# A change to a kernel

A Trainium2 kernel in raw Bass. Each change is traced through the code before it is run; then its result is given, and at the end why.

## The inputs

From the reference program:

~~~python
D_MODEL = 1024
BATCH = 1
SEQ = 256
DEPTH = 2
GRID_W = 64
CTX_LEN = 256
N_MIXERS = 3
MIX_CONV = 0
MIX_ATTN = 1
MIX_MLSTM = 2
NORM_EPS = 1e-6
FFN_HIDDEN = 2816
CONV_WIDTH = 3
ATTN_HEAD_DIM = 128
ATTN_Q_HEADS = D_MODEL // ATTN_HEAD_DIM
ATTN_KV_HEADS = 2
ATTN_GROUP = ATTN_Q_HEADS // ATTN_KV_HEADS
ATTN_Q_DIM = ATTN_Q_HEADS * ATTN_HEAD_DIM
ATTN_KV_DIM = ATTN_KV_HEADS * ATTN_HEAD_DIM
ATTN_QKV_DIM = ATTN_Q_DIM + 2 * ATTN_KV_DIM
Q_BLOCK = 128
ROPE_THETA = 10000.0
MLSTM_HEADS = 4
MLSTM_DV = D_MODEL // MLSTM_HEADS
MLSTM_DK = MLSTM_DV // 2
MLSTM_CHUNK = 64
MLSTM_KD = MLSTM_HEADS * MLSTM_DK
MLSTM_N_GATES = 4 * MLSTM_HEADS
MLSTM_KVG_DIM = MLSTM_KD + D_MODEL + MLSTM_N_GATES
MLSTM_IN_DIM = MLSTM_KVG_DIM + MLSTM_KD + D_MODEL
N_MEM = 256
D_MIX = D_MODEL
SB_HEADS = 8
SB_HEAD_DIM = (D_MIX // 2) // SB_HEADS
SB_WIDTH = SB_HEADS * SB_HEAD_DIM
SB_BLOCK = 128
RET_HEADS = 4
RET_HEAD_DIM = (D_MIX // 2) // RET_HEADS
RET_WIDTH = RET_HEADS * RET_HEAD_DIM
def setup_inputs(seed=0):
    out = dict(first_inputs(seed))
    for name, value in second_inputs(seed + 1).items():
        if name != "x":
            out[name + "_2"] = value
    return out
def setup_inputs(seed=0):
    import zlib
    import numpy as np
    out = dict(_drawn_inputs(seed))
    spreads = {}
    factors = {'attn_q_g': 6.551,
     'attn_k_g': 6.704,
     'mix_norm_2': 3.548,
     'sb_norm_2': 4.801,
     'ret_norm_2': 5.603,
     'xa_norm_2': 8.0,
     'mem_norm_2': 7.642,
     'peer_norm_2': 8.139,
     'final_norm_2': 32.161}
    for name, (base, spread) in spreads.items():
        noise = np.random.default_rng([zlib.crc32(name.encode()), seed]).standard_normal(out[name].shape)
        drawn = base * np.exp(spread * noise) if base else spread * noise
        out[name] = jnp.asarray(drawn.astype(out[name].dtype))
    for name, factor in factors.items():
        out[name] = (out[name] * factor).astype(out[name].dtype)
    return out
~~~

## The kernel

This version passes the check below. Parts that the changes do not touch are left out, as marked.

~~~python
from contextlib import ExitStack, contextmanager
import numpy as np
P = 128
D = 1024
KD = D // P
TOK = 256
F = 2816
KF = F // P
SLOTS = 4
MOD_UNITS = 144
MOD_TILE = [3, 0, 4, 5, 1, 6, 2, 7]
MOD_BY_PE, MOD_BY_DVE = (1, 4, 6), (0, 2, 3, 5, 7)
# ... lines 13 to 15 left out
UNIT = 1024
UNITS_1 = 4 * (2 * KF + 2 * KD * 2) + 24 + 8 + 12 + 8
UNITS_ROUTED = 28 + 8 + 8 + 16 + 8 + 16 + 4
UNITS_2 = UNITS_ROUTED + 2 * 128
# ... lines 20 to 24 left out
SBH, SBD = 8, 64
RH = 4
XH = 4
PH, PK, NK = 8, 16, 128
SPAN = 384
CTX, LAT = slice(0, TOK), slice(TOK, 2 * TOK)
ROUTING, SPREAD, TRIP = NK // 4, 4, 12
GROUPS = TOK // SPREAD
TRIPS, TRIP_GROUPS = (NK - ROUTING) // TRIP, TRIP * 2 // 3
# ... lines 34 to 40 stand in the diff
UNITS_H = 28
CONSTS = ["ident", "ones", "iota", "zeros"]
CONST_COLS = P * len(CONSTS) + 1
MIX_CONSTS = ["ones64", "tri", "causal", "turn_ret"]
MIX_COLS = P * len(MIX_CONSTS) + 2 * TOK + RH * SPAN
# ... lines 46 to 69 stand in the diff
def tile_out(c):
    return c + 1 + 2 * sum(c >= tiles.stop for tiles in QUERY_TILES)
def scores_out(u, s):
    return query_tiles(u).stop + 2 * u + s + 1
# ... lines 74 to 87 left out
def repeat(eng, trips, tallies, per):
    start = {t.name: t.n for t in tallies}
    with eng.Fori(0, trips) as i:
        for t in tallies:
            if per.get(t.name):
                t.loops.append((i, per[t.name]))
        yield i
        went = {t.name: t.n - start[t.name] for t in tallies if t.n != start[t.name]}
        wanted = {name: per.get(name) for name in went}
        assert went == wanted, (went, wanted)
    for t in tallies:
        if per.get(t.name):
            t.loops.pop()
            t.n = start[t.name] + trips * per[t.name]
def two_blocks(nc, io):
# ... lines 103 to 107 left out
    with ctx:
        def sb(name, cols, dt=f32):
# ... lines 110 to 121 left out
        vecs2 = sb("vecs2", VEC2_COLS)
        layer_vecs = sb("layer_vecs", LAYER_VECS)
        stats = sb("stats", 64)
# ... lines 125 to 127 left out
        roots_of, inverse_of, query_scale, key_scale, row_scale = rms[:, 0:4], rms[:, 4:8], rms[:, 8:10], rms[:, 10:12], rms[:, 12:14]
# ... lines 129 to 136 left out
            def take(self, name, cols, dt=f32, **dims):
                start, self.at = self.at, self.at + cols
                assert self.at <= self.end, (name, self.at - self.end)
                tile = nc.alloc_sbuf_tensor_at(name, [P, cols], dt, offset=region + 4 * start)[:, :]
                if dims:
                    (k, n), = dims.items()
                    tile = tile.rearrange(f"p ({k} t) -> p {k} t", **{k: n})
                return tile
# ... lines 145 to 151 left out
        def arena(first=0):
            return Area(arena_at + first, arena_cols - first)
# ... lines 154 to 191 left out
        x2 = area.take("x2", KD * TOK, k=KD)
        h2 = area.take("h2", KD * TOK, k=KD)
# ... lines 194 to 237 left out
        best_p = area.take("best_p", TOK, u32)
        half_u = area.take("half_u", 2 * TOK, u32, a=2)
        area.at += 2 * TOK
# ... lines 241 to 246 stand in the diff
        hot_area_rows = Area(0, HOT)
        hot_rows = hot_area_rows.take("hot_rows", 3 * SPREAD * P, f32r).rearrange("p (c q n) -> p c q n", c=3, q=SPREAD)
        hot_gated = hot_area_rows.take("hot_gated", 4 * SPREAD * P, f32r)\
# ... lines 250 to 271 left out
        after = P * len(MIX_CONSTS)
# ... lines 273 to 275 left out
        ident, ones = const("ident"), const("ones")
        ps_pairs = [ctx.enter_context(nc.psum_tensor(f"bank{n}", [P, 1024], f32)) for n in range(4)]
        ps = [ps_pairs[n // 2][:, n % 2 * 512:(n % 2 + 1) * 512] for n in range(8)]
# ... lines 279 to 291 left out
        def mod_col(layer, sub, kind, tile, stream, n=1):
# ... lines 293 to 301 left out
        raw_full = [sem(f"raw_full{s}") for s in range(SLOTS)]
        unit_used = sem("unit_used")
        for name in [
# ... lines 305 to 317 left out
            "key_scale", "tile_high", "tile_low",
# ... lines 319 to 325 left out
            "score_ready", "max_ready", "exp_ready", "prob_ready", "flipped", "flip_copied", "pv_ready", "o_copied",
            "z_ready", "z_copied", "soft_ready", "stick_in", "stick_summed", "stick_arg", "stick_exp", "broken", "broken_o",
            "ret_scored", "ret_decayed", "ret_o",
            "mixed_ready", "mean_ready", "centred",
            "best_ready", "gate_exp", "choice_ready", "choice_flipped", "picked_ready",
            "rows_ready", "hot_ready", "spread", "spread_kept", "spread_copied",
# ... lines 332 to 338 stand in the diff
        def tallies():
            return {n: Tally(n) for n in S}
        block = ctx.enter_context(nc.Block())
        @block.sync
        def _(sp):
            unit = Tally("unit_used")
            def issue(src, cols=UNIT):
                n = unit.n
                if n >= SLOTS:
                    sp.wait_ge(S["low_ready"], unit.value(1 - SLOTS))
                sp.dma_start(raw[:, n % SLOTS * UNIT:n % SLOTS * UNIT + cols], src).then_inc(raw_full[n % SLOTS], 16)
                unit.next()
            def stream(src, count, first=0):
                start = 0
                while unit.n < SLOTS and start < count:
                    issue(src[first + start])
                    start += 1
                trips = (count - start) // 8
                if trips:
                    with repeat(sp, trips, [unit], {"unit_used": 8}) as i:
                        for s in range(8):
                            issue(src[first + (i * 8 + (start + s))])
                for n in range(start + 8 * trips, count):
                    issue(src[first + n])
# ... lines 363 to 368 left out
            def mod_load(s, unit):
                sp.dma_start(mod_raw[:, s * UNIT:(s + 1) * UNIT], io["mod_w"][unit]).then_inc(mod_full[s], 16)
            sp.dma_start(vecs, io["vecs"]).then_inc(cond_loaded, 16)
            sp.dma_start(cond_row, io["cond_rows"]).then_inc(cond_loaded, 16)
            for s in range(8):
                mod_load(s, s)
            sp.dma_start(consts[:, :], io["consts"]).then_inc(x_loaded, 16)
            sp.dma_start(x1[:, :, CTX], io["ctx"]).then_inc(x_loaded, 16)
            sp.dma_start(x1[:, :, LAT], io["x"]).then_inc(x_loaded, 16)
            by_pe, by_dve = Tally("mod_used_pe"), Tally("mod_used_dve")
            by_dve.n = JUNK + len(MOD_BY_DVE)
            for s in range(8):
                if s in MOD_BY_PE:
                    sp.wait_ge(S["mod_used_pe"], by_pe.next())
                else:
                    sp.wait_ge(S["mod_used_dve"], by_dve.next())
# ... lines 385 to 387 left out
            sp.dma_start(vecs2[:, :], io["vecs2"]).then_inc(loaded, 16)
            sp.dma_start(tables_a, io["tables_a"]).then_inc(loaded, 16)
            for n in range(4):
# ... lines 391 to 393 left out
                if n == 3:
                    stream(io["qkv"], 12)
                    stream(io["attn_o"], 8)
                for half in range(2):
                    begun = SLOTS if n == half == 0 else 0
# ... lines 399 to 405 stand in the diff
                stream(io["xa_q"], 8, layer * 8)
                stream(io["xa_o"], 8, layer * 8)
                for u in range(4):
                    for c in query_tiles(u):
                        issue(io["peer_q"][layer * 16 + c])
                    issue(io["keys"][layer * 4 + u], 512)
                stream(io["experts"], NK, layer * 256)
                def acts_load(pair, slot, stored=1):
                    if stored:
                        sp.wait_ge(S[f"spilled{slot}"], spilled[slot].next(16 * stored))
                    sp.dma_start(acts_in[:, 2 * slot:2 * slot + 2, :], acts_dram[pair]).then_inc(S[f"acts_back{slot}"], 16)
# ... lines 417 to 420 left out
                sp.wait_ge(S["weighted"], weighted.next(2))
                acts_load(2, 0, 0)
                with repeat(sp, NK // 4 - 2, [unit, *spilled], {"unit_used": 4, "spilled0": 16, "spilled1": 16}) as i:
                    for n in range(4):
                        issue(io["experts"][i * 4 + (layer * 256 + (NK + 8 + n))])
                        if n % 2:
                            acts_load(i * 2 + (3 + n // 2), 1 - n // 2)
                sp.wait_ge(S["weighted"], weighted.next(NK - 6))
# ... lines 429 to 438 stand in the diff
            T = tallies()
            all_t = list(T.values())
            def low_part(slot):
                col = slice(slot * UNIT, (slot + 1) * UNIT)
                pool.wait_ge(S["high_ready"], T["high_ready"].next())
                pool.tensor_tensor(low[:, col], raw[:, col], high[:, col].bitcast(f32), ALU.subtract)\
                    .then_inc(S["low_ready"], 1)
            def low_parts(units):
                with repeat(pool, units // SLOTS, all_t, {"high_ready": SLOTS}):
                    for slot in range(SLOTS):
# ... lines 449 to 455 stand in the diff
                low_parts(UNITS_H - SLOTS)
                pool.wait_ge(S["head_ready"], T["head_ready"].next(4))
                for slot in range(SLOTS):
                    low_part(slot)
                low_parts(UNITS_POOL - UNITS_H - SLOTS)
                T["high_ready"].next(UNITS_2 - UNITS_POOL)
        @block.tensor
        def _(pe):
            T = tallies()
            all_t = list(T.values())
            unit = T["unit_used"]
            def take():
                slot = unit.n % SLOTS
                pe.wait_ge(S["low_ready"], unit.next())
                return [part[:, slot * UNIT:(slot + 1) * UNIT] for part in (high, low)]
# ... lines 471 to 500 left out
            def wait(name, k=1):
                pe.wait_ge(S[name], T[name].next(k))
            def stay_busy(n, bank):
                for _ in range(n):
                    pe.matmul(ps[bank][:, P:2 * P], ident, ones, start=True, stop=True)
            def norm_sums(sq, cols, gathered=True, alone=True):
                def add(k):
# ... lines 508 to 521 left out
            def norm_scale(cols, alone=True, late=False):
                if alone and not late:
                    stay_busy(*FILL_INVERSE)
                wait("inverted")
                for c in range((cols.stop - cols.start) // P):
                    mm = pe.matmul(ps[7][:, c * P:(c + 1) * P], inverse_of[:, c:c + 1].to_broadcast([P, P]), ident,
                                   start=True, stop=True)
                mm.then_inc(S["scale_ready"], 1)
                if alone:
                    stay_busy(*((2, 6) if late else FILL_TILE[cols.stop - cols.start]))
            def norm(sq, cols):
                norm_sums(sq, cols)
                norm_scale(cols)
# ... lines 535 to 540 left out
                    wait("normed", per_tile)
# ... lines 542 to 549 left out
                T["normed"].next(per_tile * (KD - KD // 2))
# ... lines 551 to 612 left out
                T["evacuated"].next(token_tiles)
# ... lines 614 to 731 left out
            for c in range(8):
                mm = pe.matmul(ps[4 + c // 4][:, c % 4 * P:(c % 4 + 1) * P], head_inverse[:, c:c + 1].to_broadcast([P, P]),
                               ident, start=True, stop=True)
# ... lines 735 to 741 left out
            wait("head_ready")
            turn_queries(2, 7)
            query(7)
            def last_queries():
# ... lines 746 to 748 left out
                mm.then_inc(S["head_summed"], 1)
            T["evacuated"].next(QH + KVH)
            wait("head_ready", 2)
            project_rows([ps[2 + s][:, 0:KVH * HD] for s in range(4)], pair_rows(h1_hi, h1_lo), KVH * HD, between=last_queries)
            T["evacuated"].next(4)
            wait("head_ready", 2)
# ... lines 755 to 763 left out
            whole = slice(0, TOK)
            T["squared"].next(KD)
            def layer_sums():
                wait("gathered")
                pe.wait_ge(S["squared"], T["squared"].value())
                for k in (0, KD - 1):
                    for c in range(2):
# ... lines 771 to 777 stand in the diff
                def between_first(u, first):
                    if u == 1:
                        layer_sums()
                    if u == 2:
                        norm_scale(whole, alone=False)
# ... lines 783 to 801 left out
                wait("mix_loaded", 16)
                for hd in range(SBH):
                    if hd >= 4:
                        wait("z_copied")
# ... lines 806 to 909 left out
                evacuated, split = T["evacuated"].n, T["split"].n + KD
# ... lines 911 to 913 left out
                            wait("tile_low", KD)
# ... lines 915 to 933 left out
                def hidden(e):
                    wait("gelu_done")
                    project(ps[e % 2][:, 0:TOK], h)
                def spread(g):
                    wait("hot_ready")
                    wait("spread_copied")
# ... lines 940 to 943 left out
                    mm.then_inc(S["spread"], 1)
# ... lines 945 to 947 left out
                wait("choice_ready")
                for a in (2, 0, 1):
                    for s in range(2):
                        mm = pe.transpose(ps[4 + a][:, s * P:(s + 1) * P], choice[:, a, s * P:(s + 1) * P], ident)
                    mm.then_inc(S["choice_flipped"], 1)
# ... lines 953 to 958 left out
                def output(b, first=False, last=False):
                    wait("weighted")
                    w = take()
                    for s in range(2):
                        for half in range(2):
                            mm = paired3(ps[4 + 2 * s + half][:, :],
# ... lines 965 to 973 stand in the diff
                    output(m % 2, first=(m == 0))
# ... lines 975 to 982 stand in the diff
                wait("rows_copied", 2)
                for k in range(KD):
                    flip_rows(0, k)
                wait("rows_copied")
                for k in range(KD):
                    if k == KD // 2:
                        wait("row_copied")
                    mm = flip_rows(1, k)
                    if k % 2:
# ... lines 992 to 1000 stand in the diff
            all_t = list(T.values())
            def wait(name, k=1):
                act.wait_ge(S[name], T[name].next(k))
            def refill():
# ... lines 1005 to 1010 left out
                act.activation(high[:, slot * UNIT:(slot + 1) * UNIT], raw[:, slot * UNIT:(slot + 1) * UNIT], ACT.Copy)\
                    .then_inc(S["high_ready"], 1)
            def used(k=1):
                for n in range(k):
                    wait("unit_used")
                    refill()
            T["gelu_done"].n = 2
            T["spread"].n = 2
            def square(x, sq, k, cols):
                act.activation(sq[:, k, cols], x[:, k, cols], ACT.Square).then_inc(S["squared"], 1)
# ... lines 1021 to 1036 left out
            def roots(cols):
                wait("summed")
                n = (cols.stop - cols.start) // P
                act.activation(roots_of[:, 0:n], ps[6][:, 0:n], ACT.Sqrt, bias=eps, scale=1.0 / D).then_inc(S["rooted"], 1)
            def shift(layer, sub, streams):
                wait("vectors_ready")
                for k in range(KD):
                    for cols, stream in streams:
                        wait("scaled")
                        out = h1_hi[:, k, cols] if len(streams) == 2 else h3_hi[:, k, :]
                        act.activation(out, h1[:, k, cols], ACT.Identity,
                                       bias=mod_col(layer, sub, 0, k, stream)).then_inc(S["normed"], 1)
# ... lines 1049 to 1084 left out
            def softmax_heads(items, scale, keys, out, n_out, ahead=None):
# ... lines 1086 to 1093 left out
                def exponentials(n):
                    wait("max_ready")
                    act.activation(probs[:, n % 2, 0:keys], score_bank(n)[:, 0:keys], ACT.Exp,
                                   bias=stats[:, 2 + n % 2:3 + n % 2], scale=scale(n),
                                   accum_out=stats[:, 4 + n % 2:5 + n % 2]).then_inc(S["exp_ready"], 1)
# ... lines 1099 to 1150 left out
            def heads_to_sbuf(parts, first):
                for u, (out, squared) in enumerate(parts):
# ... lines 1153 to 1155 left out
                    act.activation(by_halves(squared), bank, ACT.Square).then_inc(S["evacuated"], 1)
                    refill()
            def head_root(first, n):
                wait("head_summed")
                act.activation(head_roots[:, first:first + n], ps[6][:, first:first + n], ACT.Sqrt, bias=eps, scale=1.0 / HD)\
                    .then_inc(S["head_rooted"], 1)
# ... lines 1162 to 1169 left out
            for s in range(4):
                act.activation(av[:, s, :], ps[2 + s][:, 0:KVH * HD], ACT.Copy).then_inc(S["evacuated"], 1)
            T["evacuated"].next(14)
            softmax_heads([(h, qt) for h in range(QH) for qt in range(2)], lambda n: head_inverse[:, 8 + n:9 + n], 512,
                          lambda h, qt: ao_hi[:, h:h + 1, qt * P:(qt + 1) * P], 1)
            residual_squares(x1, squares1, LAT, 1)
# ... lines 1176 to 1182 stand in the diff
                act.dma_start(tables_m, io["tables_m"]).then_inc(S["mix_loaded"], 16)
                used(6)
                wait("mem_loaded", 16)
                squares(mem_raw, mem_squares, whole)
                used(4)
# ... lines 1188 to 1192 left out
                for c in range(4):
                    used(1)
                    wait("evacuated")
                    act.activation(r_g[:, c, :], r_g[:, c, :], ACT.Silu).then_inc(S["gate_ready"], 1)
                act.preload_act_table_set("natural_log_exp_and_others")
                for hd in range(SBH):
                    wait("z_ready")
                    act.activation(z[:, hd * SPAN:(hd + 1) * SPAN], ps[hd % 4][:, 0:SPAN], ACT.Copy, scale=SBD ** -0.5)\
                        .then_inc(S["z_copied"], 1)
                for half in range(2):
                    wait("z_copied", 4)
                    part = slice(half * 4 * SPAN, (half + 1) * 4 * SPAN)
                    act.activation(soft[:, part], z[:, part], ACT.Abs).then_inc(S["act_step"], 1)
                    wait("act_step")
                    act.activation(soft[:, part], soft[:, part], ACT.Exp, scale=-1.0).then_inc(S["act_step"], 1)
                    wait("act_step")
                    act.activation(soft[:, part], soft[:, part], ACT.Ln, bias=1.0).then_inc(S["soft_ready"], 1)
                def memory_keys(c, bank):
                    wait("unit_used")
                    act.activation(by_halves(x_k[:, c, :]), unpaired(ps[bank][:, 0:TOK]), ACT.Copy).then_inc(S["evacuated"], 1)
# ... lines 1213 to 1270 left out
                def tile_high(k):
                    wait("scaled")
                    act.activation(h2_hi[:, k, :], h2[:, k, :], ACT.Copy).then_inc(S["tile_high"], 1)
                for u in range(4):
# ... lines 1275 to 1286 left out
                    for s in range(2):
                        act.activation(scores[:, s, 4 * u:4 * u + 4, :],
                                       ps[key_bank(u) + s][:, :].rearrange("p (c k) -> p c k", c=4), ACT.Copy,
                                       scale=key_scale[:, s:s + 1])\
# ... lines 1291 to 1316 left out
                wait("best_ready")
                act.activation(choice[:, 2, :], choice[:, 2, :], ACT.Exp).then_inc(S["gate_exp"], 1)
# ... lines 1319 to 1322 left out
                for a, out in ((2, gates_of), (0, picked[:, 1, :]), (1, picked[:, 0, :])):
                    wait("choice_flipped")
                    act.activation(out, ps[4 + a][:, 0:TOK], ACT.Copy).then_inc(S["picked_ready"], 1)
                def keep_spread(g, first):
                    wait("spread")
                    sums = ps_pairs[1 + g % 2][:, :].rearrange("p (q n a) -> p a n q", q=SPREAD, a=2)
                    act.activation(weight_of[:, :, bass.ds(first, SPREAD)], sums[:, 0], ACT.Copy).then_inc(S["spread_kept"], 1)
# ... lines 1330 to 1339 left out
                with repeat(act, TRIPS - 1, all_t, {"unit_used": TRIP, "gelu_done": TRIP, "spread": TRIP_GROUPS,
                                                    "spilled0": 4 * TRIP, "spilled1": 4 * TRIP}) as i:
                    trip(i)
                trip(TRIPS - 1, last=True)
                for n in range(2):
                    T[f"spilled{n}"].next(16)
# ... lines 1346 to 1352 stand in the diff
                    act.activation(y_rows[:, 0, half * 512:(half + 1) * 512], ps[4 + half][:, :], ACT.Copy)\
                        .then_inc(S["rows_copied"], 1)
                wait("unit_used")
                act.activation(y_rows[:, 1, 0:512], ps[6][:, :], ACT.Copy).then_inc(S["rows_copied"], 1)
                refill()
                for b in range(4):
                    T["residual_added"].next()
# ... lines 1360 to 1370 stand in the diff
            all_t = list(T.values())
            def wait(name, k=1):
                dve.wait_ge(S[name], T[name].next(k))
            def mark(ins):
                ins.then_inc(S["dve_step"], 1)
                T["dve_step"].next()
            def settle():
                dve.wait_ge(S["dve_step"], T["dve_step"].value())
            def hold():
                dve.memset(idle[:, 13:14], 0.0)
            def invert(n):
                wait("rooted")
                dve.reciprocal(inverse_of[:, 0:n], roots_of[:, 0:n]).then_inc(S["inverted"], 1)
            def norm(x, h, cols, gains, done, split=None, inverted=False, last_low=False, kept_low=False):
                if not inverted:
                    invert((cols.stop - cols.start) // P)
                if kept_low:
                    low_parts(1)
                wait("scale_ready")
                for k in range(KD):
                    if last_low and k == 1:
                        low_parts(1)
                    for c, g in gains(k):
                        dve.scalar_tensor_tensor(out=h[:, k, c], in0=x[:, k, c], scalar=g,
                                                 in1=ps[7][:, c.start - cols.start:c.stop - cols.start],
                                                 op0=ALU.mult, op1=ALU.mult).then_inc(S[done], 1)
                    if split and k >= 1:
                        split(k - 1)
                if split:
                    split(KD - 1)
# ... lines 1401 to 1410 left out
            def low_parts(units):
                for _ in range(units):
                    slot = T["high_ready"].n % SLOTS
                    col = slice(slot * UNIT, (slot + 1) * UNIT)
                    wait("high_ready")
                    lower(low[:, col], raw[:, col], high[:, col]).then_inc(S["low_ready"], 1)
# ... lines 1417 to 1489 left out
            def late_sum(slot, u, stream):
                dve.wait_ge(S["late_used"], T["late_used"].next())
                dve.tensor_tensor_reduce(out=late_junk,
                                         in0=late_raw[:, (2 * slot + u) * UNIT:(2 * slot + u + 1) * UNIT], in1=cond_rows[:, stream, :],
                                         scale=1.0, scalar=0.0, op0=ALU.mult, op1=ALU.add,
                                         accum_out=mod_sums[:, 0, 2 * u + stream:2 * u + stream + 1])\
# ... lines 1496 to 1513 left out
                    dve.tensor_copy(by_halves(x2[:, o, :]), total).then_inc(S["residual_added"], 1)
# ... lines 1515 to 1554 left out
            for half in range(2):
                c = 16 * half
                units = list(enumerate(MOD_BY_DVE))
                for turn in ([[(u, s, stream) for u, s in units] for stream in range(2)] if half == 0 else
# ... lines 1559 to 1561 left out
                    for u, s, stream in turn:
# ... lines 1563 to 1565 left out
                        dve.tensor_tensor_reduce(out=mod_junk[:, n * UNIT:(n + 1) * UNIT],
                                                 in0=mod_raw[:, s * UNIT:(s + 1) * UNIT], in1=cond_rows[:, stream, :],
                                                 scale=1.0, scalar=0.0, op0=ALU.mult, op1=ALU.add,
                                                 accum_out=mod_sums[:, half, 2 * u + stream:2 * u + stream + 1])\
# ... lines 1570 to 1596 left out
            def modulated(layer, sub, cols, streams, **first):
                def split(k):
# ... lines 1599 to 1673 left out
                dve.tensor_tensor(part, part, tmp, ALU.add).then_inc(S["head_ready"], 1)
# ... lines 1675 to 1680 left out
                dve.tensor_tensor(part, part, tmp, ALU.add).then_inc(S["head_ready"], 1)
# ... lines 1682 to 1699 left out
            wait("head_rooted")
# ... lines 1701 to 1713 left out
            assert T["high_ready"].n == UNITS_1 + SLOTS
            whole = slice(0, TOK)
            def plain(x, parts, first, h=h2):
                def split(k):
                    wait("normed")
# ... lines 1719 to 1726 stand in the diff
                mark(dve.reciprocal(row_scale, roots_of[:, 0:2]))
                wait("scale_ready")
                mark(dve.tensor_copy(inverse_tile, ps[7][:, 0:TOK]))
# ... lines 1730 to 1748 left out
                wait("rooted")
                dve.reciprocal(inverse_of[:, 0:2], roots_of[:, 0:2]).then_inc(S["inverted"], 1)
                for c in range(4):
                    scaled_tile(r_qk[:, 4 + c, :], c)
                wait("scale_ready")
# ... lines 1754 to 1788 left out
                        dve.tensor_tensor(diag(soft, hd), diag(soft, hd), mask, ALU.mult).then_inc(S["stick_in"], 1)
# ... lines 1790 to 1796 left out
                    dve.tensor_tensor(stick[:, col], ps[hd % 4][:, 0:SPAN], z[:, col], ALU.add).then_inc(S["stick_arg"], 1)
# ... lines 1798 to 1862 left out
                    dve.wait_ge(S["evacuated"], T["evacuated"].at(evacuated + tile_out(c)))
                    lower(by_halves(p_q_lo[:, c, :]), unpaired(ps[c % 4][:, 0:TOK]), by_halves(p_q_hi[:, c, :]))\
                        .then_inc(S["split"], 1)
                def tile_low(k):
                    wait("tile_high")
                    lower(h2_lo[:, k, :], h2[:, k, :], h2_hi[:, k, :]).then_inc(S["tile_low"], 1)
                def best_16(values, src, where, groups, between=None):
                    step = iter(range(5))
                    def end():
# ... lines 1872 to 1982 left out
                    dve.tensor_tensor(out, sums[:, 1], out, ALU.add).then_inc(S["spread_copied"], 1)
                    T["spread_copied"].next()
                hold()
                with repeat(dve, TRIPS, all_t, {"spread": TRIP_GROUPS, "hot_ready": TRIP_GROUPS, "rows_ready": TRIP_GROUPS,
                                                "spread_kept": TRIP_GROUPS, "spread_copied": TRIP_GROUPS}) as i:
                    for e in range(TRIP):
# ... lines 1989 to 1994 left out
                        if e % 3 < 2:
                            wait("hot_ready")
                def weigh(m, j):
                    if m % 2 == 0:
                        wait(f"acts_back{m // 2 % 2}", 16)
                    b = m % 2
                    for out in (weighed_hi[:, b, :], weighed[:, b, :]):
                        mark(dve.tensor_tensor(out, acts_in[:, m % 4, :], weight_of[:, j, :], ALU.mult))
                    settle()
                    lower(weighed_lo[:, b, :], weighed[:, b, :], weighed_hi[:, b, :]).then_inc(S["weighted"], 1)
                dve.wait_ge(S["spread_copied"], T["spread_copied"].value(2))
# ... lines 2006 to 2008 left out
                dve.wait_ge(S["low_ready"], T["high_ready"].value())
                hold()
                with repeat(dve, NK // 4 - 1, all_t, {"unit_used": 4, "dve_step": 8, "high_ready": 4,
                                                      "acts_back0": 16, "acts_back1": 16}) as i:
                    for m in range(4):
# ... lines 2014 to 2031 stand in the diff
                                      x2[:, 2 * b:2 * b + 2, :], ALU.add).then_inc(S["residual_added"], 1)
                    own_residual(1)
                    if b:
                        next_tiles(b - 1)
                next_tiles(3)
                wait("squared", 3)
# ... lines 2038 to 2041 left out
                mark(dve.tensor_tensor(squares0[:, 0, :], squares0[:, 0, :], squares0[:, 1, :], ALU.add))
                wait("squared")
                settle()
                mark(dve.tensor_tensor(squares0[:, 0, :], squares0[:, 0, :], squares0[:, 6, :], ALU.add))
# ... lines 2046 to 2052 stand in the diff
        "ident": np.eye(P),
        "ones": np.ones((P, P)),
        "ones64": (i[:, None] // SBD == i[None, :] // SBD),
        "tri": i[:, None] >= i[None, :],
# ... lines 2057 to 2060 left out
    for name, half in (("turn_axial", 32), ("turn_ret", 64)):
# ... lines 2062 to 2100 left out
def columns(v):
    return v.reshape(-1, P).T
def features(x):
    return np.ascontiguousarray(x.T.reshape(KD, P, -1).transpose(1, 0, 2))
def kernel(**inputs):
# ... lines 2106 to 2114 left out
    experts = np.empty((2, NK, 2, P, UNIT), np.float32)
# ... lines 2116 to 2121 left out
    per_layer = [columns(np.concatenate([a[n][l] for n in
                 ("mix_norm_2", "sb_norm_2", "ret_norm_2", "xa_norm_2", "mem_norm_2", "peer_norm_2")])) for l in range(2)]
    vecs = np.concatenate([
        twice(columns(a["mod_b"])), twice(columns(a["norm_g"])), columns(a["conv_k"]), columns(a["attn_q_g"]),
        columns(a["attn_k_g"]),
        np.stack([columns(a["c"]), columns(a["c_ctx"])], axis=2).reshape(P, 16)], axis=1)
    consts, tables_a, tables_m = constant_columns()
    early, late = mod_units(a["mod_w"])
    arrays = {
# ... lines 2131 to 2137 stand in the diff
        "mem": features(a["mem_2"][0]),
        "cond_rows": np.concatenate([a["c"].reshape(1, D), a["c_ctx"].reshape(1, D)], axis=1),
        "mod_w": early,
        "mod_late": late,
# ... lines 2142 to 2159 left out
        "experts": ordered.reshape(512, P, UNIT),
    }
    nc = bacc.Bacc("TRN2", target_bir_lowering=False, num_devices=1, dynamic_dma_scratch_size=1024)
    feeds, io = {}, {}
    for name, array in arrays.items():
# ... lines 2165 to 2171 stand in the diff
~~~

## The check

Each version is built for the chip and then run in the instruction-level simulator with its race detector on. The run must end, and the outputs must be finite and agree with the reference within bounds. A version can fail by a data race, a semaphore race, a deadlock, NaN or inf, wrong values, a read of memory that it has not written, or a refusal by the build. The simulator fills memory that was never written with NaN and refuses most reads of bytes that still belong to an earlier tile.

## Change 1, to the kernel above

~~~diff
--- before.py
+++ after.py
@@ -34,7 +34,6 @@
 PAIRS = NK // 2
 UNITS_POOL = UNITS_ROUTED + NK
 FILL_SQUARES, FILL_INVERSE = {512: (5, 7), 256: (2, 7)}, (3, 7)
-FILL_END = 32
 FILL_TILE = {512: (8, 6), 256: (4, 6)}
 FILL_WEIGHED = 11
 FILL_FIRST = 5
@@ -46,24 +45,8 @@
 V_MODB, V_NORMG, V_CONVK, V_QG, V_KG, V_C = 0, 288, 384, 408, 409, 410
 VEC_COLS = 426
 LAYER_VECS = 40
-V_FINAL = 2 * LAYER_VECS
-VEC2_COLS = V_FINAL + 8
-PER_LAYER = {
-    "unit_used": UNITS_2, "mem_loaded": 16, "mix_loaded": 16, "x2_stored": 16, "x2_back": 16, "residual_added": 2 * KD + 4, "evacuated": 68,
-    "squared": 3 * KD + 2 + 4, "gathered": 4, "summed": 4, "rooted": 4, "inverted": 3, "scale_ready": 3, "normed": 4 * KD,
-    "z_ready": SBH, "z_copied": SBH, "soft_ready": 2, "stick_in": SBH, "stick_summed": SBH, "stick_arg": SBH,
-    "stick_exp": SBH, "broken": 1, "broken_o": 1,
-    "head_turned": 4, "head_ready": 4, "ret_scored": RH, "ret_decayed": RH, "ret_o": 1,
-    "head_summed": 3, "head_rooted": 2, "head_inverted": 2, "head_scaled": 2, "mean_ready": 1, "centred": 1, "mixed_ready": 1,
-    "score_ready": 2 * XH, "max_ready": 2 * XH, "exp_ready": 2 * XH, "prob_ready": 2 * XH, "flipped": 2 * XH,
-    "flip_copied": 2 * XH, "pv_ready": 2 * XH, "o_copied": 2 * XH,
-    "best_ready": 1, "gate_exp": 1, "choice_ready": 1, "choice_flipped": 3, "picked_ready": 3,
-    "rows_ready": GROUPS, "hot_ready": GROUPS, "spread": GROUPS, "spread_kept": GROUPS, "spread_copied": GROUPS,
-    "spilled0": 8 * PAIRS, "spilled1": 8 * PAIRS, "acts_back0": 8 * PAIRS, "acts_back1": 8 * PAIRS,
-    "gelu_done": NK, "weighted": NK,
-    "rows_done": 1, "rows_copied": 3, "row_copied": 1, "rows_flipped": 4, "act_step": 4 + SBH, "dve_step": 607, "high_ready": UNITS_2, "low_ready": UNITS_2,
-    "key_scale": 1, "tile_high": KD, "tile_low": KD, "split": 4 * KD + 2 * XH + 16, "gate_ready": 4, "scaled": 2 * KD,
-}
+LAYERS = 2
+VEC2_COLS = LAYERS * LAYER_VECS
 QUERY_TILES = (range(0, 5), range(5, 9), range(9, 16), range(16, 16))
 def query_tiles(u):
     return QUERY_TILES[u]
@@ -241,6 +224,10 @@
         choice = area.take("choice", 3 * TOK, a=3)
         weight_of = arena().take("weight_of", NK * TOK, j=NK)
         y_rows = arena(4096).take("y_rows", 2 * D, s=2)
+        rows_out = arena(2048).take("rows_out", 2 * D, s=2)
+        gain_rows = arena(6144).take("gain_rows", D)
+        square_rows = arena(7168).take("square_rows", 4 * 512, n=4)
+        row_parts, row_bias, row_roots, row_inverse = [stats[:, 52 + c:52 + c + n] for c, n in ((0, 4), (4, 2), (6, 2), (8, 2))]
         h2_hi = h2_area.take("h2_hi", KD * TOK, f32r, k=KD)
         h2_lo = h2_area.take("h2_lo", KD * TOK, f32r, k=KD)
         hot = Area(0, HOT).take("hot", HOT)
@@ -332,7 +319,7 @@
             "spilled0", "spilled1", "acts_back0", "acts_back1",
             "gelu_done", "weighted", "rows_done", "rows_copied", "row_copied", "rows_flipped",
             "act_step", "dve_step",
-            "out_ready", "out_stored",
+            "row_squared", "row_biased", "row_rooted", "row_inverted", "row_gained", "left_ready", "right_ready", "out_stored",
         ]:
             sem(name)
         S = sems
@@ -399,7 +386,7 @@
                     stream(io["w13"], 2 * HALF - begun, n * 2 * KF + half * 2 * HALF + begun)
                     stream_down(io["w2"][n], half)
             spilled, weighted = [Tally("spilled0"), Tally("spilled1")], Tally("weighted")
-            with repeat(sp, 2, [unit, *spilled, weighted], PER_LAYER) as layer:
+            for layer in range(LAYERS):
                 stream(io["w_in"], 28, layer * 28)
                 stream(io["xa_kv"], 16, layer * 16)
                 stream(io["w_out"], 8, layer * 8)
@@ -429,10 +416,13 @@
                 weighted.next(4)
                 acts_load(PAIRS - 1, 1, 0)
             assert unit.n == UNITS
-            stream(io["experts"], SLOTS)
-            for first, end in ((0, 4), (4, 7), (7, KD)):
-                sp.wait_ge(S["out_ready"], end)
-                sp.dma_start(io["out"][:, first:end, :], h2[:, first:end, :]).then_inc(S["out_stored"], 16)
+            sp.wait_ge(S["left_ready"], 1)
+            sp.wait_ge(S["right_ready"], 1)
+            sp.dma_start(io["out"][0], rows_out[:, 0, :]).then_inc(S["out_stored"], 16)
+            for half, ready in enumerate(("left_ready", "right_ready")):
+                sp.wait_ge(S[ready], 2)
+                sp.dma_start(io["out"][1][:, half * 512:(half + 1) * 512], rows_out[:, 1, half * 512:(half + 1) * 512])\
+                    .then_inc(S["out_stored"], 16)
             sp.wait_ge(S["out_stored"], 48)
         @block.gpsimd
         def _(pool):
@@ -449,7 +439,7 @@
                         low_part(slot)
             T["high_ready"].n = UNITS_1 + SLOTS
             T["head_ready"].n = 5
-            with repeat(pool, 2, all_t, PER_LAYER):
+            for layer in range(LAYERS):
                 pool.wait_ge(S["low_ready"], T["high_ready"].value())
                 for slot in range(SLOTS):
                     low_part(slot)
@@ -771,7 +761,7 @@
                         mm = pe.matmul(ps[6][:, c:c + 1], squares0[:, k, c * P:(c + 1) * P], ones[:, 0:1],
                                        start=(k == c == 0), stop=(k == KD - 1), skip_group_check=True)
                 mm.then_inc(S["summed"], 1)
-            with repeat(pe, 2, all_t, PER_LAYER):
+            for layer in range(LAYERS):
                 def tile_scaled(k):
                     wait("normed")
                     wait("split")
@@ -965,9 +955,10 @@
                                          [part[:, b, s * P:(s + 1) * P] for part in (weighed_hi, weighed_lo)],
                                          [part[:, half * 512:(half + 1) * 512] for part in w], first, last,
                                          skip_group_check=True)
-                        if last and s == 0:
-                            mm.then_inc(S["rows_done"], 1)
-                    mm.then_inc(unit_used, 1)
+                            if last and (layer == LAYERS - 1 or (s, half) == (0, 1)):
+                                mm.then_inc(S["rows_done"], 1)
+                    if not (last and layer == LAYERS - 1):
+                        mm.then_inc(unit_used, 1)
                 pe.wait_ge(S["gelu_done"], T["gelu_done"].value(1))
                 stay_busy(FILL_WEIGHED, 0)
                 for m in range(4):
@@ -975,8 +966,16 @@
                 with repeat(pe, NK // 4 - 2, all_t, {"unit_used": 4, "weighted": 4}):
                     for m in range(4):
                         output(m % 2)
+                wait("x2_back", 16)
+                if layer == LAYERS - 1:
+                    for s in range(2):
+                        for k in range(KD):
+                            pe.matmul(ps[4 + 2 * s + k // 4][:, k % 4 * P:(k % 4 + 1) * P], x2[:, k, s * P:(s + 1) * P], ident,
+                                      start=False, stop=False, skip_group_check=True)
                 for m in range(4):
                     output(m % 2, last=(m == 3))
+                if layer == LAYERS - 1:
+                    break
                 def flip_rows(s, k):
                     return pe.transpose(ps[k // 2][:, k % 2 * TOK + s * P:k % 2 * TOK + (s + 1) * P],
                                         y_rows[:, s, k * P:(k + 1) * P], ident)
@@ -992,9 +991,6 @@
                         mm.then_inc(S["rows_flipped"], 1)
                 T["residual_added"].next(KD // 2)
                 T["squared"].next(4)
-            stay_busy(FILL_END, 6)
-            layer_sums()
-            norm_scale(whole, alone=False)
         @block.scalar
         def _(act):
             T = tallies()
@@ -1176,7 +1172,7 @@
             act.wait_ge(loaded, 32)
             ffn(1, 2, LAT, one, (None, None), x2, squares0, (h2_hi, lambda k: vecs2[:, k:k + 1]))
             whole = slice(0, TOK)
-            with repeat(act, 2, all_t, PER_LAYER) as layer:
+            for layer in range(LAYERS):
                 used(2)
                 roots(whole)
                 act.dma_start(mem_raw, io["mem"]).then_inc(S["mem_loaded"], 16)
@@ -1346,7 +1342,12 @@
                 with repeat(act, NK // 4 - 4, all_t, {"unit_used": 4}):
                     used(4)
                 act.dma_start(x2, x2_dram).then_inc(S["x2_back"], 16)
+                if layer == LAYERS - 1:
+                    act.dma_start(gain_rows, io["final_rows"]).then_inc(S["x2_back"], 16)
                 act.preload_act_table_set("sqrt_and_others")
+                if layer == LAYERS - 1:
+                    used(12)
+                    break
                 used(15)
                 wait("rows_done")
                 for half in range(2):
@@ -1360,11 +1361,27 @@
                     act.wait_ge(S["residual_added"], T["residual_added"].value(2))
                     for k in (2 * b, 2 * b + 1):
                         act.activation(h2_hi[:, k, :], x2[:, k, :], ACT.Copy,
-                                       scale=vecs2[:, bass.ds(layer * LAYER_VECS + (LAYER_VECS + k), 1)])\
+                                       scale=vecs2[:, LAYER_VECS + k:LAYER_VECS + k + 1])\
                             .then_inc(S["normed"], 1)
                     act.activation(squares0[:, 2 * b:2 * b + 2, :], x2[:, 2 * b:2 * b + 2, :], ACT.Square)\
                         .then_inc(S["squared"], 1)
-            roots(whole)
+            def row_root(s):
+                wait("row_biased")
+                act.wait_ge(S["row_squared"], 2 * s + 2)
+                act.activation(row_roots[:, s:s + 1], row_parts[:, 2 * s + 1:2 * s + 2], ACT.Sqrt, bias=row_bias[:, s:s + 1],
+                               scale=1.0 / D).then_inc(S["row_rooted"], 1)
+            for s in range(2):
+                for half in range(2):
+                    wait("rows_done")
+                    n = 2 * s + half
+                    act.activation(square_rows[:, n, :], ps[4 + n][:, :], ACT.Square, accum_out=row_parts[:, n:n + 1])\
+                        .then_inc(S["row_squared"], 1)
+                row_root(s)
+            for s in range(2):
+                act.wait_ge(S["row_gained"], 2 * s + 1)
+                wait("row_inverted")
+                act.activation(rows_out[:, s, 0:512], y_rows[:, s, 0:512], ACT.Copy, scale=row_inverse[:, s:s + 1])\
+                    .then_inc(S["left_ready"], 1)
         @block.vector
         def _(dve):
             T = tallies()
@@ -1719,8 +1736,8 @@
                     lower(parts[1][:, k, :], h[:, k, :], parts[0][:, k, :]).then_inc(S["split"], 1)
                 T["scaled"].next(KD)
                 norm(x, h, whole, lambda k: [(whole, layer_vecs[:, first + k:first + k + 1])], "scaled", split)
-            with repeat(dve, 2, all_t, PER_LAYER) as layer:
-                mark(dve.tensor_copy(layer_vecs[:, :], vecs2[:, bass.ds(layer * LAYER_VECS, LAYER_VECS)]))
+            for layer in range(LAYERS):
+                mark(dve.tensor_copy(layer_vecs[:, :], vecs2[:, layer * LAYER_VECS:(layer + 1) * LAYER_VECS]))
                 settle()
                 wait("rooted")
                 dve.reciprocal(inverse_of[:, 0:2], roots_of[:, 0:2]).then_inc(S["inverted"], 1)
@@ -2014,18 +2031,22 @@
                         wait("unit_used")
                         weigh(m + 2, i * 4 + (m + 2))
                         low_parts(1)
-                for m in range(3):
+                for m in range(2):
                     wait("unit_used")
-                    if m < 2:
-                        weigh(m + 2, NK - 2 + m)
-                    low_parts(1)
+                    weigh(m + 2, NK - 2 + m)
+                    if layer < LAYERS - 1:
+                        low_parts(1)
+                if layer == LAYERS - 1:
+                    break
+                wait("unit_used")
+                low_parts(1)
                 wait("unit_used")
                 dve.tensor_copy(y_rows[:, 1, 512:D], ps[7][:, :]).then_inc(S["row_copied"], 1)
                 wait("x2_back", 16)
                 def next_tiles(b):
                     for k in (2 * b, 2 * b + 1):
                         lower_gained(k, x2[:, k, :], (h2_hi, h2_lo),
-                                     vecs2[:, bass.ds(layer * LAYER_VECS + (LAYER_VECS + k), 1)])
+                                     vecs2[:, LAYER_VECS + k:LAYER_VECS + k + 1])
                 for b in range(4):
                     wait("rows_flipped")
                     dve.tensor_tensor(x2[:, 2 * b:2 * b + 2, :], ps[b][:, :].rearrange("p (k t) -> p k t", k=2),
@@ -2046,7 +2067,30 @@
                 settle()
                 dve.memset(idle[:, 11:12], 0.0).then_inc(S["gathered"], 1)
                 low_parts(1)
-            norm(x2, h2, whole, lambda k: [(whole, vecs2[:, V_FINAL + k:V_FINAL + k + 1])], "out_ready")
+            def gained_rows(s, half):
+                n, cols = 2 * s + half, slice(half * 512, (half + 1) * 512)
+                wait("rows_done")
+                dve.tensor_tensor(y_rows[:, s, cols], ps[4 + n][:, :], gain_rows[:, cols], ALU.mult).then_inc(S["row_gained"], 1)
+            def row_bias_of(s):
+                dve.wait_ge(S["row_squared"], 2 * s + 1)
+                dve.tensor_scalar(row_bias[:, s:s + 1], row_parts[:, 2 * s:2 * s + 1], 1.0 / D, 1e-6, ALU.mult, ALU.add)\
+                    .then_inc(S["row_biased"], 1)
+            def scaled_rows_out(s):
+                wait("row_rooted")
+                dve.reciprocal(row_inverse[:, s:s + 1], row_roots[:, s:s + 1]).then_inc(S["row_inverted"], 1)
+                dve.wait_ge(S["row_gained"], 2 * s + 2)
+                dve.wait_ge(S["row_inverted"], s + 1)
+                dve.tensor_scalar(rows_out[:, s, 512:D], y_rows[:, s, 512:D], row_inverse[:, s:s + 1], None, ALU.mult)\
+                    .then_inc(S["right_ready"], 1)
+            dve.wait_ge(S["x2_back"], 16 * (LAYERS + 1))
+            gained_rows(0, 0)
+            row_bias_of(0)
+            gained_rows(0, 1)
+            gained_rows(1, 0)
+            row_bias_of(1)
+            gained_rows(1, 1)
+            scaled_rows_out(0)
+            scaled_rows_out(1)
 def constant_columns():
     i = np.arange(P)
     one = {
@@ -2131,7 +2175,8 @@
         "consts": consts,
         "tables_a": tables_a,
         "tables_m": tables_m,
-        "vecs2": np.concatenate(per_layer + [columns(a["final_norm_2"])], axis=1),
+        "vecs2": np.concatenate(per_layer, axis=1),
+        "final_rows": np.broadcast_to(a["final_norm_2"].reshape(1, D), (P, D)),
         "vecs": vecs,
         "x": features(a["x"][0]),
         "ctx": features(a["ctx"][0]),
@@ -2165,7 +2210,7 @@
         array = np.ascontiguousarray(array)
         feeds[f"in_{name}"] = array
         io[name] = nc.dram_tensor(f"in_{name}", array.shape, mybir.dt.from_np(array.dtype), kind="ExternalInput").ap()
-    io["out"] = nc.dram_tensor("out", (P, KD, TOK), mybir.dt.float32, kind="ExternalOutput").ap()
+    io["out"] = nc.dram_tensor("out", (2, P, D), mybir.dt.float32, kind="ExternalOutput").ap()
     two_blocks(nc, io)
     got = run_bass_kernel_spmd(nc, [feeds], core_ids=[0]).results[0]["out"]
-    return np.ascontiguousarray(np.asarray(got).transpose(2, 1, 0).reshape(1, TOK, D))
+    return np.ascontiguousarray(np.asarray(got).reshape(1, TOK, D))
~~~

### Trace

1. Hunks in order.
   - Constants: `FILL_END`, `V_FINAL` and `PER_LAYER` go. `LAYERS = 2` arrives and `VEC2_COLS` becomes 80.
   - Area: new `rows_out`, `gain_rows` and `square_rows` in the arena, and four `stats` slices at columns 52 to 61.
   - Semaphores: `out_ready` is replaced by `row_squared`, `row_biased`, `row_rooted`, `row_inverted`, `row_gained`, `left_ready`, `right_ready`.
   - Sync, gpsimd, PE, scalar, vector: `repeat(..., 2, all_t, PER_LAYER)` becomes a Python `for layer in range(LAYERS)`.
   - Sync tail: three stores from `rows_out`, counted by `out_stored`.
   - PE: `rows_done` is raised four times in layer 1 and once in layer 0. The last `unit_used` is dropped. A wait on `x2_back` and 16 matmuls adding `x2` into banks 4 to 7 are added. The layer 1 flip and the final norm go.
   - Scalar: a second DMA on `x2_back` for `gain_rows`; layer 1 breaks early; a new row-norm tail.
   - Vector: early break; a new tail `gained_rows`, `row_bias_of`, `scaled_rows_out`.
   - Host: `final_rows`, and the output shape becomes (2, P, D).

2. Arena overlaps, in f32 columns. `rows_out` takes 2048 to 4095, `y_rows` 4096 to 6143, `gain_rows` 6144 to 7167, `square_rows` 7168 to 9215. They are mutually disjoint. All lie over `weight_of`, which starts at 0 with 128 * 256 columns. Column 6144 is expert j = 24, and 9215 lies in j = 35. The `gain_rows` DMA is issued after the scalar engine has consumed `unit_used` for all but the last 12 to 16 outputs. Those outputs needed `weighed` tiles with j far above 35, and the vector engine reads `weight_of` for them in order of j. The old bytes are finished with by then.

3. Legality and layout. The PE adds `x2[:, k, s*P:(s+1)*P]` as stationary against `ident`, giving x2 transposed: tokens on partitions, feature k * 128 on columns. The destination `ps[4 + 2*s + k//4]`, columns `k%4*P`, matches the layout that the old `y_rows` copies used. `start=False` falls inside the group opened by `first=(m == 0)`, so the quadrant-and-column bits are set and the product adds. Scalar and vector reads of PSUM are allowed, and `tensor_tensor` has one PSUM input and one SBUF input. The `stats` slices end at 62 of 64. `row_bias` holds part0 / 1024 + 1e-6, and the Sqrt adds part1 / 1024, which is the right mean.

4. Removing `repeat`: what did it do besides looping? It ended with `t.n = start[t.name] + trips * per[t.name]` for every tally with an entry in `per`, touched or not. The assertion covers only tallies that moved. In Python loops a tally advances only where that engine calls `next` or `wait`. Tallies the body moves are unaffected; those it never moves stay where they were before the loop. The latter matter only if the tail uses them.

5. Scalar tail. `wait("rows_done")` was called once in layer 0, so its four tail waits ask for 2, 3, 4, 5. The PE raises 1 in layer 0 (the `(s, half) == (0, 1)` case) and 4 in layer 1, reaching 5. The waits match banks 4, 5, 6, 7.

6. Vector tail. `gained_rows` calls `wait("rows_done")` on the vector engine's own `T`. Does the body ever move that tally there? Printed uses before the tail are `unit_used`, `x2_back`, `rows_flipped`, `squared` and others. Bank 7 is evacuated after `wait("unit_used")`, not `rows_done`. No printed vector line advances it. Some vector lines are left out, so an unseen `next` is not excluded, but nothing printed points to one. From the printed lines the tail asks for 1, 2, 3, 4.

7. Those values run by hand. `gained_rows(0, 0)` waits for `rows_done` >= 1, which layer 0 already met. Its read of `ps[4]` then has no order after the PE's last writes to that bank. `gained_rows(0, 1)` waits for >= 2, which means bank 4 is done, and reads bank 5. `gained_rows(1, 0)` waits for >= 3 and reads bank 6. `gained_rows(1, 1)` waits for >= 4 and reads bank 7.

8. Does another wait close it for bank 4? Before the tail the vector engine waits for `unit_used` of two of the last four outputs in `for m in range(2)`, issues `weigh` for NK - 2 and NK - 1, and breaks. Next is `dve.wait_ge(S["x2_back"], 48)`: 16 from layer 0, 16 for the reload of `x2`, 16 for `gain_rows`. These DMAs are issued about 12 outputs before the end and say nothing about the PE's final matmuls. The PE then still has to run outputs that depend on the `weighted` just raised, all writing banks 4 to 7. So the read of bank 4 and the PE's writes are unordered, and likely overlap. For bank 5, the preceding `row_bias_of(0)` waits for `row_squared` >= 1, which implies `rows_done` >= 2, bank 4 only. The Trainium skill's PSUM page says that two engines in one bank and quadrant at once is a collision, which the hardware does not arbitrate.

9. `x2_back` on the PE. `wait("x2_back", 16)` asks for 16 in layer 0 and 32 in layer 1. In layer 1 `act.dma_start(x2, x2_dram)` and `act.dma_start(gain_rows, ...)` both raise this semaphore with no wait between. The skill's DMA page states that two DMAs in flight on one semaphore can fill each other's count, so 32 does not prove that `x2` has landed. This is a second real flaw, a semaphore race that could also show as unordered access to `x2`. With about a dozen outputs between issue and wait, both DMAs have probably landed by then, and both come from one queue; whether the detector objects is uncertain.

10. The rest of the tail. `row_root(s)` waits for `row_biased` s + 1 and `row_squared` 2s + 2; the vector side waits for `row_squared` 1 and 3, so no cycle forms. Each output half of `rows_out` follows its root and its gained half. Row 0 is stored after `left_ready` and `right_ready` reach 1, row 1 after each reaches 2, and 48 matches three stores.

11. The sync queue drops the four dummy units. The scalar engine uses only `used(12)` in layer 1, and the vector engine skips `low_parts` in its last turns, consistent with four fewer units to refill. No deadlock appears here.

12. Weighing. The shared `x2_back` count is met earlier in program order but depends on completion order. The vector engine's stale `rows_done` count leaves bank 4 unordered on every schedule unless an unseen line advances it. The forecast is a data race in PSUM, with a semaphore race as the main alternative.

Verdict before the run: it fails with a data race (chance of passing: 7 in 100).

### Result

The version failed with a semaphore race.

~~~text
SemaphoreRace: PE (I-17404) waits for semaphore $127 x2_back >= 32, which can be met by Activation (I-21703) (incremented it to 32) and also by Activation (I-21704) (incremented it to 48): on hardware the wait may pass after either.
~~~

## Trying a fix

Step 9: I-21703 is likely the `x2` reload and I-21704 the `gain_rows` load; either can supply the 32 that PE I-17404 awaits on `x2_back`. `gain_rows` needs its own semaphore. Steps 6 to 8 found `gained_rows` one `rows_done` short; `row_squared` orders each bank and separates its readers.

~~~diff
--- before.py
+++ after.py
@@ -321,4 +321,5 @@
             "act_step", "dve_step",
             "row_squared", "row_biased", "row_rooted", "row_inverted", "row_gained", "left_ready", "right_ready", "out_stored",
+            "gain_loaded",
         ]:
             sem(name)
@@ -1344,5 +1345,5 @@
                 act.dma_start(x2, x2_dram).then_inc(S["x2_back"], 16)
                 if layer == LAYERS - 1:
-                    act.dma_start(gain_rows, io["final_rows"]).then_inc(S["x2_back"], 16)
+                    act.dma_start(gain_rows, io["final_rows"]).then_inc(S["gain_loaded"], 16)
                 act.preload_act_table_set("sqrt_and_others")
                 if layer == LAYERS - 1:
@@ -2070,5 +2071,5 @@
             def gained_rows(s, half):
                 n, cols = 2 * s + half, slice(half * 512, (half + 1) * 512)
-                wait("rows_done")
+                dve.wait_ge(S["row_squared"], n + 1)
                 dve.tensor_tensor(y_rows[:, s, cols], ps[4 + n][:, :], gain_rows[:, cols], ALU.mult).then_inc(S["row_gained"], 1)
             def row_bias_of(s):
@@ -2083,5 +2084,5 @@
                 dve.tensor_scalar(rows_out[:, s, 512:D], y_rows[:, s, 512:D], row_inverse[:, s:s + 1], None, ALU.mult)\
                     .then_inc(S["right_ready"], 1)
-            dve.wait_ge(S["x2_back"], 16 * (LAYERS + 1))
+            dve.wait_ge(S["gain_loaded"], 16)
             gained_rows(0, 0)
             row_bias_of(0)
~~~

With `gain_rows` on `gain_loaded`, only the `x2` reloads raise `x2_back`, so 32 needs both of them. Each `gained_rows` now follows the square of its bank, which follows `rows_done` 2 to 5. `row_root(0)` needs `row_biased` 1, which needs only `row_squared` 1, so no cycle forms. One more semaphore is small against the 256 on the core, of which some are reserved. The main risk is another fault hidden in left-out lines, such as the new `stats` columns. Chance of passing: 85 in 100.

The patched version passed the check.

The pass confirms that the second DMA on `x2_back` was the reported race; the patched version was not run on a chip. The patch cures it. The `row_squared` change was never tested alone, and step 6's count rests partly on left-out vector lines. The forecast's "needs only `row_squared` 1" is false: `row_bias_of(0)` also follows the wait on `gain_loaded`.

## Why change 1 failed

The deciding rule is on the Trainium skill's DMA page: completion is not FIFO per issuing engine, and two DMAs in flight on one semaphore can fill each other's count. The page reports stale reads from this on trn2, so a chip can add incomplete `x2` into banks 4 to 7. Before the change each layer's `x2_back` came from one DMA, 16 per layer.

The trace in hindsight. Step 9 named the fault correctly, then discounted it: "both DMAs have probably landed by then, and both come from one queue". Likely timing orders nothing, and the DMA page denies order on one queue. With no wait between the two `dma_start` lines, the ambiguity holds on every schedule, and the PE meets its wait before the tail that step 12 preferred.

The second fault, steps 6 to 8, was never reported by a run. On the printed lines each vector `wait("rows_done")` is one short for all four banks: values 1 to 4 against 2 to 5 needed. Step 12 speaks of bank 4 only. Even with right counts, the scalar and vector engines would both be released to read bank `4 + n` by the same increment, and reads that overlap are a collision by the PSUM page; no step visited this. The patched version waits for `row_squared` >= `n + 1` instead, so it has neither problem.

Step 8 is wrong to put the DMAs about 12 outputs before the end: layer 0's `used(15)` plus one `wait("unit_used")` counts 16. Of these, 12 come before the PE's wait on `x2_back`, as step 9 has it.

To carry over. When a change hangs a second DMA on an existing semaphore, check every wait on that count: if both can be in flight and the wait means only one of them, it is a race, whatever the queue or the time between.
